# A change to a kernel

A Trainium2 kernel in raw Bass. Each change is traced through the code before it is run; then its result is given, and at the end why.

## The inputs

From the reference program:

~~~python
D_MODEL = 1024
BATCH = 1
SEQ = 512
DEPTH = 1
CTX_LEN = 256
GRID_W = 64
D_MIX = D_MODEL
D_CONV = D_MIX // 2
D_RWKV = D_MIX - D_CONV
RWKV_HEAD = 64
RWKV_HEADS = D_RWKV // RWKV_HEAD
W_LORA = 64
A_LORA = 64
G_LORA = 128
N_DIR = 2
D_FF = ((8 * D_MODEL // 3 + 127) // 128) * 128
PROJ = 3 * D_CONV + 3 * D_RWKV + W_LORA + A_LORA + G_LORA
RMS_EPS = 1e-6
GN_EPS = 64e-5
DECAY_SCALE = math.exp(-0.5)
MIX_WIDTH = D_MODEL
HG_HEADS = 4
HG_DK = 128
HG_DV = 128
HG_KEY_WIDTH = HG_HEADS * HG_DK
HG_VAL_WIDTH = HG_HEADS * HG_DV
HG_CHUNK = 64
ATT_HEADS = 8
ATT_KV_HEADS = 2
ATT_GROUP = ATT_HEADS // ATT_KV_HEADS
ATT_HD = 64
ATT_Q_WIDTH = ATT_HEADS * ATT_HD
ATT_KV_WIDTH = ATT_KV_HEADS * ATT_HD
WINDOW = 128
ATT_BLOCK = 128
HG_COLS = 2 * HG_KEY_WIDTH + 2 * HG_VAL_WIDTH
ATT_COLS = ATT_Q_WIDTH + 2 * ATT_KV_WIDTH
IN_COLS = HG_COLS + ATT_COLS
D_FF_2 = 2816
CONV_W = 3
EPS = 1e-6
_drawn_inputs = setup_inputs
def setup_inputs(seed=0):
    out = dict(first_inputs(seed))
    for name, value in second_inputs(seed + 1).items():
        if name != "x":
            out[name + "_2"] = value
    return out
def setup_inputs(seed=0):
    import zlib
    import numpy as np
    out = dict(_drawn_inputs(seed))
    spreads = {}
    factors = {'ctx': 3.706,
     'c_ctx': 8.0,
     'rw_w_up': 3.573,
     'rw_k_k': 8.0,
     'rw_k_a': 5.677,
     'rw_ln_g': 3.886,
     'rw_ln_b': 8.0,
     'ffn_conv_b': 8.0,
     'b_attn_2': 3.978,
     'hg_norm_w_2': 5.973,
     'sinks_2': 8.0,
     'norm_ffn_w_2': 3.902,
     'conv_b_2': 5.795,
     'final_norm_w_2': 2.865}
    for name, (base, spread) in spreads.items():
        noise = np.random.default_rng([zlib.crc32(name.encode()), seed]).standard_normal(out[name].shape)
        drawn = base * np.exp(spread * noise) if base else spread * noise
        out[name] = __import__('jax').numpy.asarray(drawn.astype(out[name].dtype))
    for name, factor in factors.items():
        out[name] = (out[name] * factor).astype(out[name].dtype)
    return out
~~~

## The kernel

This version passes the check below. Parts that the changes do not touch are left out, as marked.

~~~python
from contextlib import ExitStack
import numpy as np
import concourse.bass as bass
from concourse import mybir
F32 = mybir.dt.float32
F32R = mybir.dt.float32r
U32 = mybir.dt.uint32
ALU = mybir.AluOpType
ACT = mybir.ActivationFunctionType
AX = mybir.AxisListType
P = 128
D = 1024
KB = D // P
TX = 512
TC = 256
# ... lines 16 to 19 left out
GRID_W = 64
GRID_H = TX // GRID_W
# ... lines 22 to 33 left out
NQ = 8
# ... lines 35 to 78 left out
        before, upto = (t < s, t <= s) if d == 0 else (t > s, t >= s)
# ... lines 80 to 97 left out
STAGES = (("ADA1", 8, 1), ("W_IN", 8, 2), ("W_INB", 1, 3), ("W_INC", 4, 4), ("ADA2", 16, 1), ("W_OUT", 4, 2),
# ... lines 99 to 101 left out
for _name, _slots, _per in STAGES:
    SLOT[_name] = _g
    for _ in range(_slots):
# ... lines 105 to 108 left out
PIECE, FREED = {}, []
_n = 0
for _name, _slots, _per in STAGES:
    PIECE[_name] = _n
    for _ in range(_slots):
        if _name not in WHOLE:
            _n += 1 if _name.startswith("DOWN") else 2
            FREED.append(("w_lo", _n))
        else:
            FREED.append(("product", DONE[len(FREED)]))
def in_pairs(eng, n, body, peel=False):
    first = 0
    if peel:
        body(0, 0)
        body(0, 1)
        first = 1
    with eng.Fori(first, n // 2) as i:
        body(i, 0)
        body(i, 1)
    if n % 2:
        body(n // 2, 0)
def two_blocks(nc, xT, ctxT, vec, con, band, w8, w11, lora, gup, outT):
    with ExitStack() as ctx:
# ... lines 132 to 137 left out
        banks = [ctx.enter_context(nc.psum_tensor(f"bank{b}", [P, 512], F32)) for b in range(8)]
# ... lines 139 to 142 left out
        mod = sb("mod", [P, 6 * KB, 2])
        gains = sb("gains", [P, 3, KB])
# ... lines 145 to 147 left out
        rstd_c = sb("rstd_c", [P, TC])
# ... lines 149 to 158 left out
        hf_lo = overlay("hf_lo", at_h, F32R, KB, TX)
        hf_hi = overlay("hf_hi", at_h + KB * TX, F32R, KB, TX)
        at_w = at_h + 2 * KB * TX
        w_up = [overlay(f"w_up{c}", at_w + c * 2 * KB * P, F32R, 2, KB, P) for c in range(2)]
# ... lines 163 to 165 left out
        w_down = [overlay(f"w_down{c}", a, F32R, 2, HALF, P) for c, a in enumerate((at_ffn + n_ffn, at_w))]
        def low_high(name, at, at_high, n, t):
            lo = overlay(f"{name}_lo", at, F32R, n, t)
            return overlay(f"{name}_hi", at_high, F32R, n, t), lo
        def pieces(name, *at):
            return [overlay(f"{name}{c}", a, F32R, 2, KB, P) for c, a in enumerate(at)]
# ... lines 172 to 175 left out
        hc_ = low_high("hc", at_n + KB * TX, at_s + KB * TX, KB, TC)
# ... lines 177 to 185 left out
        w_of = {"W_IN": w_in, "W_INB": w_in, "W_INC": w_in, "W_OUT": w_out, "UP1": w_up, "W_IN2": w_in2,
                "W_OUT2": w_out2, "UP2": w_up}
        arena = sb("arena", [P, NARENA])
        class Area:
            def __init__(self, at=0, of=None):
                self.at, self.of = at, arena if of is None else of
            def take(self, *shape):
# ... lines 193 to 197 left out
                return a.rearrange(f"p ({names}) -> p {names}",
                                   **{f"d{i}": n for i, n in enumerate(shape)}) if len(shape) > 1 else a
        def vcol(name, *shape):
# ... lines 201 to 205 left out
            return a.rearrange(f"p ({names}) -> p {names}", **{f"d{i}": n for i, n in enumerate(shape)})
        def kcol(name, *shape):
            o, w = CON[name]
            a = k_[:, o:o + w]
            if not shape:
                return a
            names = " ".join(f"d{i}" for i in range(len(shape)))
            return a.rearrange(f"p ({names}) -> p {names}", **{f"d{i}": n for i, n in enumerate(shape)})
        def spread(a, *shape):
            return a.unsqueeze(len(a.shape)).broadcast_to([P, *shape])
        ident, ones, headones = kcol("ident"), kcol("ones"), kcol("headones")
        select = kcol("sel", 2, 2)
        quarters = kcol("sums")
        headpair = headones[:, ::HD]
        maskw, masky1 = kcol("maskw", 2, LEVELS - 1, 32), kcol("masky1", 2, 32)
        masknr, maskkr = kcol("masknr", 2, 2 * L), kcol("maskkr", 2, 2 * L)
        reset = kcol("reset")
        level = k_[:, AT_LEVEL:AT_LEVEL + NLEVEL].rearrange("p (l t) -> p l t", l=HLEV)
        hf_b = Area(at_h + KB * TX).take(KB, TX)
        sq_out2 = Area(0).take(KB, TX)
        acc_out = Area(40100).take(TX)
        acc_down = [Area(at_mix + c * TX).take(TX) for c in range(2)]
        A1 = Area()
        kv = A1.take(9, TT)
        px = A1.take(17, TX)
        kk = A1.take(4, TT)
        y_conv, rT, g_lo = px[:, 0:4], px[:, 12:16], px[:, 16]
        y_sum, bonus = px[:, 4:8], px[:, 8:12]
        kT, vT, lowT = kv[:, 0:4], kv[:, 4:8], kv[:, 8]
        staged = A1.at
        h = A1.take(KB, TX)
        hc = A1.take(KB, TC)
        ctx_sb = px[:, 0:4].rearrange("p a (b t) -> p (a b) t", b=2)
        ada_w = [Area(staged + 6144 + 2 * KB * P * g) for g in range(7)] + [Area(0)]
        ada_w = [a.take(2, KB, P) for a in ada_w]
        ada_row = Area(2 * KB * P).take(4, 4 * P)
        gates = Area(staged).take(2, 2, NC, NJ, L)
        at_scan = staged + 4 * NC * NJ * L
        kk_sq = Area(9 * TT + 4 * TX).take(NJ, TT)
        at_up = at_scan + 4 * KB * P
        up = Area(at_up).take(2, 2, 4, P)
        rkr = Area(at_up + 16 * P).take(4, TX)
        gup_sb = Area(NARENA - 4 * P).take(4 * P)
        xa = Area(0, x[:, :, :].rearrange("p k t -> p (k t)"))
        v_tok = xa.take(NC, NJ, L)
        ada_row2 = xa.take(2, P)
        stat = xa.take(TT // P, 2 * NJ)
        AS, AV = Area(at_scan), Area(4 * TT)
        class Scan:
            def __init__(self):
                self.S = AS.take(2, NJ, HD)
                self.w6 = AS.take(NJ, L)
                self.Y1 = AS.take(NJ, L)
                self.pe = AS.take(NJ, L + 1)
            def rest(self, d):
                A = AS if d else AV
                self.ktrt = A.take(3, NJ, 2 * L)
                self.nr, self.kr = (A.take(2, NJ, 2 * L) for _ in range(2))
                self.cum = A.take(NJ, L)
                self.bh, self.kh, self.X, self.Y, self.gu = (AS.take(NJ, L) for _ in range(5))
                self.w = AS.take(NJ, 32)
                self.tok = AS.take(2, NJ, L)
# ... lines 268 to 270 left out
        for d, sc in enumerate(scans):
# ... lines 272 to 274 left out
        yst, yc, ysq, y_free, y_free2, y_free3, y_rwkv = (A3.take(4, TX) for _ in range(7))
# ... lines 276 to 278 left out
        pad = [A4.take(GRID_H + 2, GRID_W + 2) for _ in range(2)]
        pad1 = [a.rearrange("p y x -> p (y x)")[:, 0:TX + 2] for a in pad]
        conv = [A4.take(TX) for _ in range(2)]
        silu = [A4.take(TX) for _ in range(2)]
        tap_w = [A4.take(10) for _ in range(2)]
# ... lines 284 to 286 left out
        kz = [A5.take(HC + TX) for _ in range(2)]
# ... lines 288 to 294 left out
        v_ch, k_ch, sT, S2, qe, ec, ke, k_tok2, v_tok2 = (A6.take(NH, HC) for _ in range(9))
        de = [A6.take(NH * HC) for _ in range(2)]
        zz = [A6.take(NH * HC) for _ in range(2)]
# ... lines 298 to 305 left out
        hi, nm, dsk, den, esk = (A6.take(NQ) for _ in range(5))
# ... lines 307 to 309 left out
        sem("product", "taken")
        sem("silu_c", "ada_row", "ada_turned", "mod", "squares", "square_sum", "mean_sq", "root", "root_mm", "sq_acc", "normed")
        sem("w_hi", "w_lo", "h_f", "h_hi", "act_hi", "act_lo")
# ... lines 313 to 327 left out
        class Steps:
            def __init__(self, eng, name):
                self.eng, self.sem, self.n, self.per, self.i = eng, s[name], 0, 0, 0
            def do(self, ins):
                ins.then_inc(self.sem, 1)
# ... lines 333 to 357 left out
        st = rstd_c[:, 0:8]
# ... lines 359 to 365 left out
        def _(sp):
            def load(g, i, src, at, used):
                if used is not None:
                    sp.wait_ge(s[used[0]], used[1])
                if src is w8:
# ... lines 371 to 376 left out
            def load_stage(name, src, at, begun=0):
                g = SLOT[name]
                _, n, per = next(st for st in STAGES if st[0] == name)
                for u in range(begun, min(2, n)):
                    load(g + u, 0, src, at + u, FREED[g + u - 2] if g > FIRST else None)
                if n > 3:
                    with sp.Fori(1, n // 2) as i:
                        for u in range(2):
                            by, n0 = FREED[g + u]
                            step = FREED[g + u + 2][1] - n0
                            load(g + u, i, src, at + u, (by, n0 - step + step * i))
# ... lines 388 to 395 left out
            sp.dma_start(ctx_sb, ctxT).then_inc(s["ctx_in"], 16)
# ... lines 397 to 404 left out
            sp.wait_ge(s["product"], DONE[SLOT["W_IN"] - 1])
# ... lines 406 to 414 left out
            sp.wait_ge(s["normed"], 6 * KB)
# ... lines 416 to 420 left out
            for k in range(0, KB, 2):
                sp.wait_ge(s["normed"], 8 * KB + k + 2)
# ... lines 423 to 425 left out
        def _(pe):
            mm = nc.tensor.matmul
            def ada_rows(w, out):
                for k in range(2):
                    for q in range(4):
                        last = mm(out[32 * q:32 * q + 32, :].rearrange("r (c m) -> r c m", c=2), siluc[:, 2 * q + k, :],
                                  w[:, :, 2 * q + k, :], start=k == 0, stop=k == 1, tile_position=(0, 32 * q))
                last.then_inc(s["product"], 1)
            def ada_sums(g):
                pe.wait_ge(s["ada_row"], g + 1)
                for m in range(2 * g, 2 * g + 2):
                    last = mm(banks[3][:, 2 * m:2 * m + 2], ada_row[:, m // 4, P * (m % 4):P * (m % 4) + P], quarters,
# ... lines 438 to 440 left out
            def sum_squares(sq, bank, t):
                for k in range(KB):
                    pe.wait_ge(s["squares"], norms[0] * KB + k + 1)
                    last = mm(bank[:, 0:t], ones, sq[:, k, :], start=k == 0, stop=k == KB - 1)
                last.then_inc(s["square_sum"], 1)
                norms[0] += 1
            def blocks_summed(sums, src, first, last):
                for b, to in enumerate(sums):
                    ins = mm(to, src[:, P * b:P * b + P], ones[:, 0:1], start=first, stop=last)
                return ins
            def sum_rest(acc, count):
                pe.wait_ge(s["sq_acc"], count)
                blocks_summed(sums_a, acc, True, False)
            def sum_last(sq, count):
                pe.wait_ge(s["squares"], count)
                blocks_summed(sums_a, sq, False, True).then_inc(s["square_sum"], 1)
            def root_spread(bank, at):
                for b in range(4):
                    last = mm(bank[:, P * b:P * b + P], st[:, at + b:at + b + 1].broadcast_to([P, P]), ident, start=True,
                              stop=True)
                last.then_inc(s["root_mm"], 1)
            def of_block(a, k):
                return a[k // 4][:, k % 4, :] if isinstance(a, list) else a[:, k, :]
            def split_product(out, w, n, hi, lo, k0, first, last, when=None):
                for k in range(n):
                    if when is not None:
                        pe.wait_ge(s[when[0]], when[1] + k + 1)
                    for m, (a, b) in enumerate(((0, lo), (1, hi), (0, hi))):
# ... lines 469 to 488 stand in the diff
                    body(0, 0)
                    body(0, 1)
                    body(1, 0)
                    before_last()
                    body(1, 1)
                else:
                    in_pairs(pe, n, body, peel=True)
            def head_sums():
                pe.wait_ge(s["head_sq"], NJ)
                pe.wait_ge(s["taken"], 27)
                for j in range(NJ):
                    for b in range(TT // P):
                        last = mm(banks[7][:, 8 * b + 2 * j:8 * b + 2 * j + 2], kk_sq[:, j, P * b:P * b + P], headpair,
                                  start=True, stop=True)
                last.then_inc(s["head_sum"], 1)
# ... lines 504 to 509 stand in the diff
                            pe.wait_ge(s[("gate_in", "val_free")[c]], 2 * i + used + u - 1)
                        first = isinstance(i, int) and i == 0 and u == 0 and c == 0
                        split_product(banks[2 * u + c][:, :], w_up[c], KB, hf_hi, hf_lo, 0, True, True,
                                      ("normed", normed) if first else None)
                        if isinstance(i, int) and i == 0 and u == 0 and beside:
                            beside[c]()
                in_pairs(pe, FB, body, peel=True)
            def ffn_down(name, taken, used):
                n0 = PIECE[name]
                def tile(i, m):
                    start = isinstance(i, int) and m == 0
                    if start:
                        pe.wait_ge(s["gate_in"], used + FB - 1)
                    else:
                        pe.wait_ge(s["taken"], taken + 2 * i + m - 1)
                    for half in range(2):
                        pe.wait_ge(s["w_lo"], 4 * i + n0 + 2 * m + half + 1)
                        split_product(banks[m][:, :], w_down[half], HALF, act_hi, act_lo, HALF * half,
                                      half == 0, half == 1, ("act_lo", used + HALF * half) if start else None)
                tile(0, 0)
                tile(0, 1)
                with pe.Fori(1, KB // 2) as i:
                    tile(i, 0)
                    tile(i, 1)
            pe.wait_ge(s["con_in"], 16)
            sum_squares(hc, banks[0], TC)
# ... lines 536 to 544 left out
            stage("W_IN", [(0, hx, TX), (1, hx, TX)], 0, normed=0)
            pe.wait_ge(s["taken"], 16)
            pe.wait_ge(s["normed"], 2 * KB)
            stage("W_INB", [(0, hx, TX), (1, hx, TX), (1, hc_, TC)], 16)
            pe.wait_ge(s["taken"], 19)
            stage("W_INC", [(0, hx, TX), (0, hc_, TC), (1, hx, TX), (1, hc_, TC)], 19, before_last=head_sums)
# ... lines 551 to 553 left out
            def tiles(out, lhs, rhs):
                for j in range(NJ):
                    for r in HALVES:
                        last = mm(out(j, r), lhs(j, r), rhs(j, r), start=True, stop=True)
                return last
            def kk_spread(j):
                if j:
                    pe.wait_ge(s["pre_out"], j)
                for b in range(TT // P):
                    out = banks[7][:, P * b:P * b + P] if b < 2 else banks[6][:, P * (b - 2):P * (b - 2) + P]
                    for e, r in enumerate(HALVES):
                        last = mm(out[r], stat[:, b, 2 * j + e:2 * j + e + 1].broadcast_to([P, HD]), ident, start=True,
                                  stop=True)
                last.then_inc(s["pre_mm"], 1)
            def gate_terms(i):
# ... lines 569 to 572 left out
                for k, (out, r) in enumerate(((w, HALVES[0]), (a, HALVES[1]))):
                    mm(out[:, :], up[r, d, k, j, :], lowT[r, TC:TT], start=True, stop=True)
                for k in range(2):
                    last = mm(c[:, TC * k:TC * k + TC], up[:, d, k, j, :], lowT[:, 0:TC], start=True, stop=True)
# ... lines 577 to 583 left out
            def bonus_sum(j):
                pe.wait_ge(s["pre_out"], NJ + NC // 2 + j - 1)
                mm(banks[6 + j % 2][:, :], headones, rkr[:, j, :], start=True, stop=True).then_inc(s["pre_mm"], 1)
            pe.wait_ge(s["taken"], TAKEN_IN)
# ... lines 588 to 611 left out
            def scores_b(q, d):
# ... lines 613 to 619 left out
                if q > 0:
                    pe.wait_ge(s[("ada_row", "mod")[d]], (8, 1)[d] + min(q, 8))
# ... lines 622 to 631 left out
            def turned(m, d):
                sc = scans[d]
                done("kr", d, m + 1)
                for k, src in enumerate((sc.bh, sc.kh)):
# ... lines 636 to 638 left out
            def state_in(n, d):
# ... lines 640 to 643 left out
                for j in range(NJ):
                    out = bank[d][3][:, L * j:L * j + L]
                    for r in HALVES:
                        mm(out[r], sc.ktrt[r, n % 3, j, 0:L], sc.S[r, n % 2, j, :], start=True, stop=False)
                    for r in HALVES:
                        last = mm(out[r], sc.kr[r, n % 2, j, 0:L], v_in[r, j, :], start=False, stop=True)
# ... lines 650 to 656 left out
            def state_terms(n, d):
# ... lines 658 to 661 left out
                for j in range(NJ):
                    out = bank[d][3][:, L * j:L * j + L]
                    for r in HALVES:
                        mm(out[r], sc.tok[r, 0, j, :], sc.gu[r, j, :], start=True, stop=False)
                    for r in HALVES:
                        last = mm(out[r], sc.tok[r, 1, j, :], v_in[r, j, :], start=False, stop=True)
                last.then_inc(s[f"ds_mm{d}"], 1)
            def results(n, d):
# ... lines 670 to 672 left out
                pe.wait_ge(s[("ada_row", "mod")[d]], (8, 1)[d] + min(n + 2, 8))
                v_in = v_tok[:, place(d, n) // L]
                for j in range(NJ):
                    out = bank[d][0][:, L * j:L * j + L]
                    for r in HALVES:
                        mm(out[r], sc.S[r, n % 2, j, :], sc.ktrt[r, n % 3, j, L:2 * L], start=True, stop=False)
                    for r in HALVES:
                        mm(out[r], v_in[r, j, :], sc.kr[r, n % 2, j, L:2 * L], start=False, stop=False)
                    for r in HALVES:
                        last = mm(out[r], sc.gu[r, j, :], sc.nr[r, n % 2, j, L:2 * L], start=False, stop=True)
# ... lines 683 to 706 left out
            def ada_parts(n):
                done("nr", 0, n + 2)
                for u in range(2):
# ... lines 710 to 712 left out
                    for k in range(KB // 2):
                        for q in range(4):
                            b = KB * (q // 2) + 4 * (q % 2) + k
                            last = mm(banks[0][32 * q:32 * q + 32, P * u:P * u + P], siluc[:, 4 * (q % 2) + k, :],
                                      w[:, b, :], start=k == 0, stop=k == KB // 2 - 1,
                                      tile_position=(0, 32 * q))
                    last.then_inc(s["product"], 1)
            def ada_select(n):
                pe.wait_ge(s["ada_row"], 8 + n + 2)
                done("nr", 1, n + 2)
                for u in range(2):
                    for c in range(2):
                        last = mm(banks[4][:, 4 * u + 2 * c:4 * u + 2 * c + 2], ada_row2[:, u, :], select[:, c, :],
# ... lines 726 to 788 left out
            for j in range(NJ):
                mm(banks[j][:, :], headones, y_sum[:, j, :], start=True, stop=True).then_inc(s["y_mean"], 1)
            for j in range(NJ):
                mm(banks[4 + j][:, :], gup_sb[:, j * P:(j + 1) * P], g_lo, start=True,
                   stop=True).then_inc(s["gate_mm"], 1)
            for j in range(NJ):
                pe.wait_ge(s["head_sq"], NJ + j + 1)
                for b in range(4):
                    last = mm(banks[0][:, 8 * b + 2 * j:8 * b + 2 * j + 2], ysq[:, j, P * b:P * b + P], headpair,
# ... lines 798 to 800 left out
            for j in range(NJ):
                for b in range(4):
                    for e, r in enumerate(HALVES):
                        last = mm(banks[j][r, P * b:P * b + P], yst[:, b, j, e:e + 1].broadcast_to([P, HD]), ident,
                                  start=True, stop=True)
                last.then_inc(s["y_root_mm"], 1)
            pe.wait_ge(s["normed"], 3 * KB)
# ... lines 808 to 816 left out
            pe.wait_ge(s["taken"], 43 + KB - 1)
# ... lines 818 to 822 left out
            mm(sums_b[3], acc_down[1][:, last_block], ones[:, 0:1], start=True, stop=False)
            mm(sums_b[3], hf_b[:, KB - 1, last_block], ones[:, 0:1], start=False,
# ... lines 825 to 828 left out
            stage("W_IN2", [(0, h2, TX), (1, h2, TX)], 51, normed=4 * KB)
            pe.wait_ge(s["taken"], 51 + 22)
            def mixer2(i):
                first = isinstance(i, int) and i == 0
# ... lines 833 to 837 left out
                for j in range(4):
                    for g in range(2):
                        last = mm(banks[4 + j][:, 256 * g:256 * g + 256], q_ch[:, j, :],
# ... lines 841 to 848 left out
                for l in range(1, HLEV + 2):
# ... lines 850 to 854 left out
                    for hd in range(NH):
                        zl = zz[l % 2].rearrange("p (h t) -> p h t", h=NH)
                        if l <= HLEV:
                            last = mm(heads(b)[:, hd, :], zl[:, hd, :], zl[:, hd, :], start=True, stop=True)
                        else:
                            last = mm(heads(b)[:, hd, :], k_ch[:, hd, :], q2d(i, hd), start=True, stop=True)
# ... lines 861 to 870 left out
                for hd in range(NH):
                    mm(heads(banks[3])[:, hd, :], v_tok2[:, hd, :], sT[:, hd, :], start=True, stop=False)
                    last = mm(heads(banks[3])[:, hd, :], S2[:, hd, :], qe[:, hd, :], start=False, stop=True)
# ... lines 874 to 882 left out
                for hd in range(NH):
                    last = mm(heads(banks[3])[:, hd, :], k_tok2[:, hd, :], v_tok2[:, hd, :], start=True, stop=True)
# ... lines 885 to 891 left out
                for j in range(4):
                    for n, (g, c) in enumerate(((0, 0), (0, 1), (1, 0), (1, 1))):
                        last = mm(heads(banks[5])[:, j, :], vz[:, g, c, :], pT[:, 4 * j + 2 * g + c, :],
# ... lines 895 to 901 left out
            with pe.Fori(1, NB) as i:
                mixer2(i)
            pe.wait_ge(s["h_S"], NB)
            for hd in range(NH):
                pe.wait_ge(s["head_sq"], 2 * NJ + hd + 1)
                mm(banks[hd][:, :], ones, sq2[:, hd, :], start=True, stop=True).then_inc(s["head_sum"], 1)
            pe.wait_ge(s["normed"], 7 * KB)
# ... lines 909 to 922 left out
        def _(se):
# ... lines 924 to 938 left out
            def high(w, g, blocks, at, used, i, step):
                slot_ready(se, g, i)
                se.wait_ge(s["product"], used + step * i)
                act_f(w[:, 0], slot_view(g)[:, at:at + blocks, :], ACT.Copy).then_inc(s["w_hi"], 1)
            def split_up(name, i, u, c):
                p0 = DONE[SLOT[name] - 1]
                used = p0 if isinstance(i, int) and i == 0 and u == 0 else p0 + 2 * u - 2 + c + 1
                high(w_of[name][c], SLOT[name] + u, KB, c * KB, used, i, 4)
            def split_down(name, i, m, half):
                p0 = DONE[SLOT[name] - 1]
                start = isinstance(i, int) and i == 0 and m == 0
                g = SLOT[name] + 2 * m + half
                slot_ready(se, g, 2 * i)
                if not (start and half == 0):
                    se.wait_ge(s["product"], p0 if start else p0 + 2 * m + half - 1 + 4 * i)
# ... lines 954 to 958 left out
            def squares_split(name, taken, to, gain=None, then=None):
                for j in range(4):
                    for c in range(2):
# ... lines 962 to 964 left out
                        elif then:
                            high(w_up[c], SLOT[then], KB, c * KB, DONE[SLOT[name] - 1], 0, 0)
                        se.wait_ge(s["taken"], taken + m + 1)
                        if gain is not None:
                            act_f(hf_hi[:, m, :], x[:, m, :], ACT.Copy, scale=gain[:, m:m + 1]).then_inc(s["h_hi"], 1)
                        act_f(to[:, m, :], x[:, m, :], ACT.Square).then_inc(s["squares"], 1)
            split_n = [0]
            def split_input(to, src, ready, count):
                for k, (a, b) in enumerate(zip(to, src)):
                    se.wait_ge(s[ready], count + k + 1)
                    act_f(a, b, ACT.Copy).then_inc(s["h_hi"], 1)
            def split_normed(shift, to=hf_hi, src=hf):
                for k in range(KB):
                    se.wait_ge(s["h_f"], split_n[0] + k + 1)
                    bias = 0.0 if shift is None else shift[:, k:k + 1]
                    act_f(to[:, k, :], src[:, k, :], ACT.Copy if shift is None else ACT.Identity,
                          bias=bias).then_inc(s["h_hi"], 1)
                split_n[0] += KB
            se.wait_ge(s["ctx_in"], 16)
            squares(ctx_sb, hc)
            se.wait_ge(s["x_in"], 16)
            squares(x, h)
            root(rstd_c[:, :])
            root(rstd[:, :])
            for g in range(8):
                if g == 7:
                    for c in range(2):
                        high(w_in[c], FIRST, KB, c * KB, 5, 0, 0)
                se.wait_ge(s["product"], g + 1)
                at = 2 * P * (g % 2)
                act_f(ada_row[:, g // 2, at:at + 2 * P], banks[4 + g % 4][:, 0:2 * P],
                      ACT.Copy).then_inc(s["ada_row"], 1)
            split_normed(mod[:, 0:8, 0], hx[0], h)
            split_normed(mod[:, 0:8, 1], hc_[0], hc)
            def take(to, bank, product, **kw):
                se.wait_ge(s["product"], product)
                act_f(to, bank, ACT.Copy, **kw).then_inc(s["taken"], 1)
            p_in = DONE[SLOT["W_IN"] - 1]
            def next_high(name, i, u, c, used, step):
                g = SLOT[name] + u + 1
                high(w_of[name][c], g, KB, c * KB, used, i, step)
            def take_x(i, u):
                for c in range(2):
                    m = 4 * i + 2 * u + c
                    next_high("W_IN", i, u, c, p_in + 2 * u + c + 1, 4)
                    take(px[:, m, :] if isinstance(i, int) else px[:, bass.ds(m, 1), :], banks[2 * u + c][:, :],
                         p_in + 4 * i + 2 * u + c + 1)
            in_pairs(se, 8, take_x)
            next_high("W_INB", 0, 0, 0, p_in + 17, 0)
            take(px[:, 16, :], banks[0][:, :], p_in + 17)
            next_high("W_INB", 0, 0, 1, p_in + 19, 0)
            take(kv[:, 0, TC:TT], banks[1][:, :], p_in + 18)
            take(kv[:, 0, 0:TC], banks[2][:, 0:TC], p_in + 19)
            def take_xc(i, u):
                for c in range(4):
                    m = 1 + 4 * i + 2 * u + c // 2
                    to = kv[:, bass.ds(m, 1), TC:TT] if c % 2 == 0 else kv[:, bass.ds(m, 1), 0:TC]
                    if c % 2 == 0 and not (isinstance(i, int) and i == 1 and u == 1):
                        next_high("W_INC", i, u, c // 2, p_in + 19 + 4 * u + c + 2, 8)
                    take(to, banks[4 * u + c][:, 0:TX if c % 2 == 0 else TC], p_in + 20 + 8 * i + 4 * u + c)
            def key_squares(j):
                act_f(kk_sq[:, j, :], kT[:, j, :], ACT.Square, scale=vcol("kk")[:, j:j + 1]).then_inc(s["head_sq"], 1)
            take_xc(0, 0)
            se.wait_ge(s["taken"], 23)
            se.wait_ge(s["conv_ready"], 1)
            for j in range(3):
                key_squares(j)
            take_xc(0, 1)
            se.wait_ge(s["taken"], 25)
            key_squares(3)
            take_xc(1, 0)
            se.wait_ge(s["head_rec"], 1)
            act_f(stat, stat, ACT.Sqrt).then_inc(s["head_root"], 1)
            take_xc(1, 1)
            se.wait_ge(s["taken"], TAKEN_IN)
            act_f(lowT[0:64, :], lowT[0:64, :], ACT.Tanh).then_inc(s["low_tanh"], 1)
            for i in range(2 * NJ):
# ... lines 1042 to 1044 left out
                for k, b in enumerate((w, a)):
# ... lines 1046 to 1059 left out
            def decay_exps(q):
                for d, sc in enumerate(scans):
# ... lines 1062 to 1068 left out
                for d, sc in enumerate(scans):
# ... lines 1070 to 1084 left out
            for n in range(-2, NC):
# ... lines 1086 to 1092 left out
                if -1 <= n < 7:
                    se.wait_ge(s["product"], DONE[SLOT["ADA2"] + 2 * (n + 1) + 1])
# ... lines 1095 to 1119 left out
            split_normed(mod[:, 3 * KB:4 * KB, 0])
            def ffn(first, up, down, taken, name):
# ... lines 1122 to 1125 left out
                def first_tap(i, u):
                    se.wait_ge(s["first_tap"], 4 * i + 2 * u + 1)
                    se.wait_ge(s["gate_in"], 2 * i + u + 1)
                    if not (isinstance(i, int) and i == 0):
# ... lines 1130 to 1132 left out
                def body(i, u, last=False):
                    start = isinstance(i, int) and i == 0
                    if not (start and first == 0):
                        se.wait_ge(s["conv"], first + 2 * i + u - 1)
                    if name == 1:
                        f0 = VEC["fcw"][0] + 10 * (2 * i + u)
                        act_f(tap_w[u], v[:, bass.ds(f0, 10)], ACT.Copy).then_inc(s["first_tap"], 1)
                        se.wait_ge(s["product"], p0 + 4 * i + 2 * u + 1)
# ... lines 1141 to 1163 left out
                with se.Fori(1, FB // 2 - 1) as i:
# ... lines 1165 to 1168 left out
                def tile(i, m, last=False):
# ... lines 1170 to 1172 left out
                    se.wait_ge(s["taken"], taken + 2 * i + m + 1)
# ... lines 1174 to 1179 left out
                with se.Fori(0, KB // 2 - 1) as i:
# ... lines 1181 to 1187 left out
            split_normed(None, h2[0], h)
# ... lines 1189 to 1191 left out
            def take2(i, u):
                for c in range(2):
                    m = 4 * i + 2 * u + c
                    next_high("W_IN2", i, u, c, p_in2 + 2 * u + c + 1, 4)
                    take(pr[:, m, :] if isinstance(i, int) else pr[:, bass.ds(m, 1), :], banks[2 * u + c][:, :],
                         p_in2 + 4 * i + 2 * u + c + 1)
            in_pairs(se, 8, take2)
            bias = vcol("batt")
            for j in range(4):
                next_high("W_IN2", 4, j // 2, j % 2, p_in2 + j + 1, 4)
                act_f(aq[:, j, :], banks[j][:, :], ACT.Identity, bias=bias[:, j:j + 1]).then_inc(s["taken"], 1)
            se.wait_ge(s["pads2"], 4)
            se.wait_ge(s["product"], p_in2 + 21)
            act_f(kz[0][0:64, HC:], banks[0][0:64, :], ACT.Identity, bias=bias[0:64, 4:5]).then_inc(s["act_step"], 1)
            act_f(kz[1][64:128, HC:], banks[0][64:128, :], ACT.Identity,
                  bias=bias[64:128, 4:5]).then_inc(s["taken"], 1)
            se.wait_ge(s["product"], p_in2 + 22)
            act_f(vp[:, HC:], banks[1][:, :], ACT.Identity, bias=bias[:, 5:6]).then_inc(s["taken"], 1)
# ... lines 1210 to 1216 left out
            def mixer2(i):
                first = isinstance(i, int) and i == 0
# ... lines 1219 to 1257 left out
            with se.Fori(1, NB) as i:
# ... lines 1259 to 1274 left out
        def _(pool):
# ... lines 1276 to 1278 left out
            pool.wait_ge(s["product"], DONE[SLOT["ADA2"] - 1])
            for d, sc in enumerate(scans):
# ... lines 1281 to 1294 left out
            for n in range(-2, NC - 2):
                q = n + 2
                for d, sc in enumerate(scans):
# ... lines 1298 to 1301 left out
                for d, sc in enumerate(scans):
# ... lines 1303 to 1306 left out
                for d, sc in enumerate(scans):
                    done("einv", d, q + 1)
                    times(sc.bh, sc.bh, sc.cum, "bh", d)
                if q >= NCC:
                    for d, sc in enumerate(scans):
# ... lines 1312 to 1314 left out
                for d, sc in enumerate(scans):
# ... lines 1316 to 1320 left out
            def accumulate(pairs, base):
                n = len(pairs)
                for k in range(1, KB - 1):
                    pool.wait_ge(s["squares"], base + n * (k + 1))
                    for e, (acc, sq) in enumerate(pairs):
                        if k > 1:
                            steps.last(n - 1 if k < KB - 2 else n - 1 - e)
                        ins = nc.gpsimd.tensor_tensor(acc, sq[:, 0, :] if k == 1 else acc, sq[:, k, :], ALU.add)
                        if k < KB - 2:
                            steps.do(ins)
                        else:
                            ins.then_inc(s["sq_acc"], 1)
            accumulate([(acc_out, hf)], 2 * KB)
            def act_low(first):
                with nc.gpsimd.Fori(0, FB // 2) as i:
# ... lines 1336 to 1342 left out
            pool.wait_ge(s["taken"], 51)
# ... lines 1344 to 1350 left out
            def mixer2(i):
                first = isinstance(i, int) and i == 0
# ... lines 1353 to 1366 left out
            pool.wait_ge(s["taken"], 73)
# ... lines 1368 to 1370 left out
            with pool.Fori(1, NB) as i:
                mixer2(i)
            accumulate([(acc_out, sq_out2)], 5 * KB)
            pool.wait_ge(s["taken"], 81)
# ... lines 1375 to 1379 left out
        def _(dve):
# ... lines 1381 to 1389 left out
            def token_means(to, sums, inc=None):
                norms[0] += 1
                dve.wait_ge(s["square_sum"], norms[0])
                for b, a in enumerate(sums):
# ... lines 1394 to 1398 left out
            def token_roots_twice():
# ... lines 1400 to 1404 left out
                for b, a in enumerate(sums_b):
# ... lines 1406 to 1412 left out
            def norm(to, src, r, gain):
                for k in range(KB):
                    V.scalar_tensor_tensor(to[:, k, :], src[:, k, :], gain[:, k:k + 1], r, ALU.mult,
                                           ALU.mult).then_inc(s["normed"], 1)
            split_n = [0]
            split_n = [0]
            def low_input(low, whole, high):
                split_n[0] += 1
                dve.wait_ge(s["h_hi"], split_n[0])
                V.tensor_tensor(low, whole, high, ALU.subtract).then_inc(s["normed"], 1)
            def norm_split(gain, shift=None, to=hf, src=x, r=rstd[:, :], parts=(hf_hi, hf_lo)):
                for k in range(KB + 1):
                    if k < KB:
                        V.scalar_tensor_tensor(to[:, k, :], src[:, k, :], gain[:, k:k + 1], r, ALU.mult,
                                               ALU.mult).then_inc(s["h_f"], 1)
                    if k > 0:
                        high, low, whole = parts[0][:, k - 1, :], parts[1][:, k - 1, :], to[:, k - 1, :]
                        if shift is None:
                            low_input(low, whole, high)
                        else:
                            split_n[0] += 1
                            dve.wait_ge(s["h_hi"], split_n[0])
                            V.scalar_tensor_tensor(low, whole, shift[:, k - 1:k], high, ALU.add,
                                                   ALU.subtract).then_inc(s["normed"], 1)
            def rooted():
                norms_done[0] += 1
                dve.wait_ge(s["root"], norms_done[0])
            def root_spread(n):
                dve.wait_ge(s["root_mm"], n)
            def low_up(name, i, u, c):
                dve.wait_ge(s["w_hi"], 4 * i + PIECE[name] + 2 * u + c + 1)
                w = w_of[name][c]
                V.tensor_tensor(w[:, 1], slot_view(SLOT[name] + u)[:, c * KB:c * KB + KB, :], w[:, 0],
                                ALU.subtract).then_inc(s["w_lo"], 1)
            def low_down(name, i, m, half):
                dve.wait_ge(s["w_hi"], 4 * i + PIECE[name] + 2 * m + half + 1)
                w = w_down[half]
                V.tensor_tensor(w[:, 1], slot_view(SLOT[name] + half, HALF), w[:, 0],
                                ALU.subtract).then_inc(s["w_lo"], 1)
            norms_done = [0]
            dve.wait_ge(s["vec_in"], 16)
            mean_square(rstd_c[:, :], banks[0], TC)
            mean_square(rstd[:, :], banks[1], TX)
            for c in range(2):
                low_up("W_IN", 0, 0, c)
            dve.wait_ge(s["ada_turned"], 1)
            V.tensor_tensor(mod[:, 0:16, :], banks[3][:, 0:32].rearrange("p (m c) -> p m c", c=2),
                            spread(vcol("adab")[:, 0:16], 16, 2), ALU.add).then_inc(s["mod"], 1)
            dve.wait_ge(s["mod"], 1)
            for c in range(2):
                steps.do(V.scalar_tensor_tensor(gains[:, c, :], mod[:, 8:16, c], 1.0, vcol("n1"), ALU.add,
                                                ALU.mult))
            steps.last()
# ... lines 1466 to 1472 stand in the diff
                        low_up(name, i, u, c)
                slot(0, 1)
                with dve.Fori(1, n // 2) as i:
                    slot(i, 0)
                    slot(i, 1)
                slot(n // 2, 0)
            def low_slot(i, u):
# ... lines 1480 to 1485 stand in the diff
            cw = vcol("conva", 3, 4)
            cb, u_, t_ = px[:, 0:4], px[:, 4:8], px[:, 8:12]
            low_slot(4, 0)
            dve.wait_ge(s["taken"], 12)
            steps.do(V.tensor_tensor(u_, u_, t_, ALU.mult))
            steps.last()
            for j in range(4):
                steps.do(V.tensor_scalar(t_[:, j, :], u_[:, j, :], cw[:, 1, j:j + 1], None, ALU.mult))
            low_slot(4, 1)
            steps.last()
            for j in range(4):
                steps.do(V.scalar_tensor_tensor(t_[:, j, 1:TX], u_[:, j, 0:TX - 1], cw[:, 0, j:j + 1],
                                                t_[:, j, 1:TX], ALU.mult, ALU.add))
            steps.last()
            for j in range(4):
                steps.do(V.scalar_tensor_tensor(t_[:, j, 0:TX - 1], u_[:, j, 1:TX], cw[:, 2, j:j + 1],
                                                t_[:, j, 0:TX - 1], ALU.mult, ALU.add))
            steps.last()
            V.tensor_tensor(cb, cb, t_, ALU.mult).then_inc(s["conv_ready"], 1)
            low_slot(5, 0)
            low_slot(5, 1)
            dve.wait_ge(s["taken"], 25)
            for j in range(NJ):
                V.scalar_tensor_tensor(rkr[:, j, :], rT[:, j, :], vcol("rk")[:, j:j + 1], kT[:, j, TC:TT], ALU.mult,
                                       ALU.mult).then_inc(s["rkr"], 1)
            low_up("W_IN", 6, 0, 0)
            low_up("W_IN", 6, 0, 1)
# ... lines 1513 to 1546 left out
            def keys(q):
                for d, sc in enumerate(scans):
# ... lines 1549 to 1552 left out
                for d, sc in enumerate(scans):
# ... lines 1554 to 1599 left out
            def state_out(n):
                for d, sc in enumerate(scans):
# ... lines 1602 to 1616 left out
            for n in range(-2, NC):
# ... lines 1618 to 1636 left out
                if ada:
                    at = 16 + 4 * (n + 1)
                    dve.wait_ge(s["ada_turned"], n + 3)
                    V.tensor_tensor(mod[:, at:at + 4, :], banks[4][:, 0:8].rearrange("p (m c) -> p m c", c=2),
                                    spread(vcol("adab")[:, at:at + 4], 4, 2), ALU.add).then_inc(s["mod"], 1)
# ... lines 1642 to 1704 left out
            def residual_tile(p0, p, m, bank, gate):
                dve.wait_ge(s["product"], p0 + p)
                xm = x[:, m, :] if isinstance(m, int) else x[:, bass.ds(m, 1), :].rearrange("p a t -> p (a t)")
                if gate is None:
                    V.tensor_tensor(xm, bank[:, :], xm, ALU.add).then_inc(s["taken"], 1)
                else:
                    V.scalar_tensor_tensor(xm, bank[:, :], mod[:, bass.ds(gate + m, 1), 0], xm, ALU.mult,
                                           ALU.add).then_inc(s["taken"], 1)
            def residual(name, gate=None, low=None, then=None):
                p0 = DONE[SLOT[name] - 1]
                def low_part(m):
                    split_n[0] += 1
                    dve.wait_ge(s["h_hi"], split_n[0])
                    V.scalar_tensor_tensor(hf_lo[:, m, :], x[:, m, :], low[:, m:m + 1], hf_hi[:, m, :], ALU.mult,
                                           ALU.subtract).then_inc(s["normed"], 1)
                for j in range(4):
                    for c in range(2):
# ... lines 1722 to 1727 left out
                        if low is not None and m > 0:
                            low_part(m - 1)
                if low is not None:
# ... lines 1731 to 1733 left out
            steps.do(V.scalar_tensor_tensor(gain2[:, :], mod[:, 4 * KB:5 * KB, 0], 1.0, vcol("n2"), ALU.add,
# ... lines 1735 to 1740 left out
            norm_split(gain2, mod[:, 3 * KB:4 * KB, 0], r=banks[4][:, :])
            def ffn(first, up, down, taps, per, gate=None, scale=None):
                p0 = DONE[SLOT[up] - 1]
                def body(i, u, last=False):
                    if not last:
                        low_up(up, i + u, 1 - u, 0)
                    if scale is not None:
                        dve.wait_ge(s["product"], p0 + 4 * i + 2 * u + 1)
# ... lines 1749 to 1760 left out
                    if scale is not None:
                        steps.do(V.tensor_tensor(silu[u], silu[u], scale, ALU.mult))
                        steps.last()
                    dve.wait_ge(s["product"], p0 + 4 * i + 2 * u + 2)
# ... lines 1765 to 1768 left out
                with dve.Fori(1, FB // 2 - 1) as i:
# ... lines 1770 to 1783 left out
                with dve.Fori(0, KB // 2 - 1) as i:
# ... lines 1785 to 1788 left out
            def taps_grid(i, u):
                to = conv[u].rearrange("p (y x) -> p y x", y=GRID_H)
                for n in range(1, 9):
                    if n > 1:
                        steps.last()
                    ins = V.scalar_tensor_tensor(to, pad[u][:, n // 3:n // 3 + GRID_H, n % 3:n % 3 + GRID_W],
                                                 tap_w[u][:, n:n + 1], to, ALU.mult, ALU.add)
                    if n < 8:
                        steps.do(ins)
                ins.then_inc(s["conv"], 1)
            def taps_causal(i, u):
# ... lines 1800 to 1802 left out
                for n in range(1, 3):
                    steps.last()
                    ins = V.scalar_tensor_tensor(conv[u], pad1[u][:, n:n + TX], v[:, bass.ds(f0 + n, 1)], conv[u],
                                                 ALU.mult, ALU.add)
                    if n < 2:
                        steps.do(ins)
                ins.then_inc(s["conv"], 1)
# ... lines 1810 to 1815 left out
            norm_split(gain2, to=h, r=banks[4][:, :], parts=h2)
# ... lines 1817 to 1824 left out
            dve.wait_ge(s["taken"], 73)
# ... lines 1826 to 1843 left out
            def mixer2(i):
                first = isinstance(i, int) and i == 0
# ... lines 1846 to 1856 left out
                steps.do(V.tensor_reduce(hi, pp, AX.X, ALU.max))
                steps.last()
                steps.do(V.tensor_tensor(hi, hi, sink_order, ALU.max))
                steps.last()
                V.tensor_scalar(nm, hi, -1.0, None, ALU.mult).then_inc(s["a_nm"], 1)
                V.tensor_tensor(dsk, sink_order, hi, ALU.subtract).then_inc(s["a_ds"], 1)
# ... lines 1863 to 1932 left out
            with dve.Fori(1, NB) as i:
# ... lines 1934 to 2040 left out
~~~

## The check

Each version is built for the chip and then run in the instruction-level simulator with its race detector on. The run must end, and the outputs must be finite and agree with the reference within bounds. A version can fail by a data race, a semaphore race, a deadlock, NaN or inf, wrong values, a read of memory that it has not written, or a refusal by the build. The simulator fills memory that was never written with NaN and refuses most reads of bytes that still belong to an earlier tile.

## Change 1, to the kernel above

~~~diff
--- before.py
+++ after.py
@@ -469,20 +469,35 @@
                         ins = mm(out, w[:, a, k, :], of_block(b, k0 + k),
                                  start=first and k == 0 and m == 0, stop=last and k == n - 1 and m == 2)
                 ins.then_inc(s["product"], 1)
+            def paired_product(outs, ws, hi, lo, normed):
+                for k in range(KB):
+                    pe.wait_ge(s["normed"], normed + k + 1)
+                    for out, w in zip(outs, ws):
+                        for m, (a, b) in enumerate(((0, lo), (1, hi), (0, hi))):
+                            ins = mm(out, w[:, a, k, :], of_block(b, k), start=k == 0 and m == 0,
+                                     stop=k == KB - 1 and m == 2)
+                        if k == KB - 1:
+                            ins.then_inc(s["product"], 1)
             def stage(name, prods, taken, normed=None, before_last=None):
                 n0 = PIECE[name]
                 n = next(st[1] for st in STAGES if st[0] == name)
                 q = len(prods)
                 def body(i, u):
                     start = isinstance(i, int) and i == 0
+                    if start and u == 0 and normed is not None:
+                        pe.wait_ge(s["w_lo"], n0 + 2)
+                        if taken > 1:
+                            pe.wait_ge(s["taken"], taken)
+                        paired_product([banks[c][:, 0:t] for c, (_, _, t) in enumerate(prods)], w_of[name],
+                                       *prods[0][1], normed)
+                        return
                     for c, (blk, (hi, lo), t) in enumerate(prods):
                         pe.wait_ge(s["w_lo"], 4 * i + n0 + 2 * u + blk + 1)
                         if not start:
                             pe.wait_ge(s["taken"], 2 * q * i + taken + q * u + c + 1 - 2 * q)
                         if before_last and (i, u, c) == (1, 1, 3):
                             pe.wait_ge(s["head_rec"], 1)
-                        split_product(banks[q * u + c][:, 0:t], w_of[name][blk], KB, hi, lo, 0, True, True,
-                                      ("normed", normed) if start and u == 0 and c == 0 and normed is not None else None)
+                        split_product(banks[q * u + c][:, 0:t], w_of[name][blk], KB, hi, lo, 0, True, True)
                 if n == 1:
                     body(0, 0)
                 elif before_last:
@@ -504,6 +519,10 @@
             def ffn_up(name, used, normed, beside=()):
                 n0 = PIECE[name]
                 def body(i, u):
+                    if isinstance(i, int) and i == 0 and u == 0 and not beside:
+                        pe.wait_ge(s["w_lo"], n0 + 2)
+                        paired_product([banks[c][:, :] for c in range(2)], w_up, hf_hi, hf_lo, normed)
+                        return
                     for c in range(2):
                         pe.wait_ge(s["w_lo"], 4 * i + n0 + 2 * u + c + 1)
                         if not (isinstance(i, int) and i == 0):
@@ -1466,7 +1485,6 @@
             rooted()
             rooted()
             norm_split(gains[:, 0], mod[:, 0:8, 0], h, x, rstd[:, :], hx)
-            norm_split(gains[:, 1], mod[:, 0:8, 1], hc, ctx_sb, rstd_c[:, :], hc_)
             def low_pieces(name, n):
                 def slot(i, u):
                     for c in range(2):
@@ -1480,6 +1498,7 @@
                 for c in range(2):
                     low_up("W_IN", i, u, c)
             low_slot(0, 1)
+            norm_split(gains[:, 1], mod[:, 0:8, 1], hc, ctx_sb, rstd_c[:, :], hc_)
             with dve.Fori(1, 4) as i:
                 low_slot(i, 0)
                 low_slot(i, 1)
~~~

### Trace

1. The diff, hunk by hunk.
 - PE, new `paired_product`: for each k it waits `normed`, then issues three matmuls into each of the outs. It increments `product` once per out at k = 7.
 - PE, `stage.body`: the i=0, u=0 trip with `normed` set waits `w_lo >= n0 + 2`, waits `taken` if it is above 1, calls `paired_product` on banks 0 and 1, and returns. The old `("normed", normed)` argument disappears from the remaining `split_product` call; on the other trips it was `None` already.
 - PE, `ffn_up.body`: the same for the first trip when `beside` is empty (banks 0 and 1, `w_up`).
 - DVE: `norm_split(gains[:, 1], ..., hc, ctx_sb, ...)` moves from before `low_pieces` to after `low_slot(0, 1)`. It touches `hc`, `hc_`, `h_f`, `h_hi` and `normed`.

2. `paired_product` counts. For W_IN, prods are `(0, hx, TX), (1, hx, TX)`, so there are two outs of 512 fp32, one bank each. The groups are interleaved but lie in different banks. On k=0, m=0 each has `start=True`, and the Trainium skill's PSUM page puts the cleared zero region at the one bank written, so neither group clears the other's bits. Each stops at k=7, m=2. `product` rises by 2, as it did from two `split_product` calls. The order within a k (high weight with low input, low with high, high with high) is unchanged, so the sums are the same.

3. Weights for that trip. `w_lo >= n0 + 2` covers pieces 0 and 1, which come from `low_up("W_IN", 0, 0, c)`. The matmul reads `w[:, 0]` too. That was written by ACT's `high`, and `low_up` waits `w_hi` before it increments `w_lo`, so this read is covered as well.

4. Are banks 0 and 1 free at that trip? They were last read by `mean_square(rstd_c[:, :], banks[0], TC)` and `mean_square(rstd[:, :], banks[1], TX)` on DVE. The `rooted()` waits and the h norms follow from those results, and PE now waits for `normed >= 1` before its first matmul. The W_IN call passes `taken = 0`, so there is no extra wait, and the old trip had none either. This closes on the `normed` wait.

5. Input halves. `normed` k+1 is posted by the low-part instruction on DVE, which itself waited on `h_hi` k+1. The high part of block k is therefore complete as well. This closes.

6. Now the moved norm on DVE. The new order is: `low_up("W_IN", 0, 0, c)` for c = 0, 1 (printed earlier), the mod and gains work, `norm_split(... h ...)`, `low_slot(0, 1)`, `norm_split(... hc ...)`, then `Fori(1, 4)`. Does `low_slot(0, 1)` depend on anything that now needs the later hc norm?

7. `low_slot(0, 1)` calls `low_up("W_IN", 0, 1, c)`, whose first line is `dve.wait_ge(s["w_hi"], 4 * i + PIECE[name] + 2 * u + c + 1)`. With i=0, u=1 this asks for PIECE + 3, then PIECE + 4. PIECE["W_IN"] must be 0: the passing `low_up("W_IN", 0, 0, c)` can only be met by the two `high` calls ACT makes at g == 7, which give `w_hi` = 1 and 2. So the waits are for 3 and 4.

8. Who posts `w_hi` = 3? `high` runs on ACT only. After the g == 7 pair, ACT's printed program is contiguous:
 - the rest of the ADA1 loop;
 - `split_normed(mod[:, 0:8, 0], hx[0], h)`;
 - `split_normed(mod[:, 0:8, 1], hc_[0], hc)`;
 - definitions only;
 - `in_pairs(se, 8, take_x)`, whose `next_high("W_IN", 0, 0, 0, p_in + 1, 4)` is the third `high`.
 So `w_hi` = 3 comes after both `split_normed` calls.

9. ACT's second `split_normed` starts with `split_n[0] = 8` and waits `se.wait_ge(s["h_f"], split_n[0] + k + 1)`, so for k=0 it waits `h_f >= 9`. `h_f` is incremented in `norm_split` on DVE, once per k < 8. After the h norm the value is 8. The ninth increment belongs to the moved hc norm.

10. By hand, then:
 - DVE finishes the h norm (`h_f` = 8, `normed` = 8) and reaches `w_hi >= 3` with `w_hi` = 2.
 - ACT finishes the first `split_normed` (`h_hi` = 8) and reaches `h_f >= 9` with `h_f` = 8.
 - PE runs `paired_product` and posts p_in + 1 and p_in + 2. Its next trip (0, 1) waits `w_lo >= 3` with `w_lo` = 2.
 - DVE cannot reach the hc norm before `w_hi` = 3, and ACT cannot reach the third `high` before `h_f` = 9. The cycle is closed.

11. Can another producer break the cycle? In the printed lines `h_f` is incremented nowhere but in `norm_split`, and `w_hi` nowhere but in `high`. `squares` and `root` on ACT have their bodies left out, but they run before the g loop, where a `w_hi` increment would break the 1-and-2 counts the passing code needs. In the old order DVE issued both norms before `low_slot(0, 1)`, so ACT got through its sixteen `h_f` waits first. That property is exactly what the move removes.

12. Remaining places, briefly. W_IN2 starts with `taken = 51` and waits for it explicitly, and its `normed` base is 4*KB. The `ffn_up` shortcut posts two `product` increments like the old trip and waits `w_lo` n0 + 2. W_INB's `normed >= 2 * KB` needs the hc norm, which the stall never lets run. None of these is met before the stall.

13. Weighing. The cycle between DVE (`w_hi >= 3`, ahead of the hc norm) and ACT (`h_f >= 9`, ahead of the third `high`) holds on every schedule, because both waits sit in fixed program order. It comes early, before the second W_IN product. No race or wrong value was found ahead of it, and the paired matmuls look sound. The forecast is that the kernel stops for ever just after the first pair of W_IN products.

Verdict before the run: it deadlocks (chance of passing: 2 in 100).

### Result

The version deadlocked.

~~~text
DeadlockException: Deadlock detected!
simulate(): machine quiescent with 60 timeline(s) still parked — deadlock:
  core 0 I-10436: parked on SemWait { wait: SyncWait { sync_type: semaphore, id: 104, ant_name: Some("con_in2"), wait_mode: sem_ge_imm, wait_value: Some(16), wait_reg: None }, receive_overhead_ns: 8 }
  core 0 I-10955: parked on SemWait { wait: SyncWait { sync_type: semaphore, id: 124, ant_name: Some("w_hi"), wait_mode: sem_ge_imm, wait_value: Some(3), wait_reg: None }, receive_overhead_ns: 7 }
  core 0 I-13699: parked on SemWait { wait: SyncWait { sync_type: semaphore, id: 125, ant_name: Some("w_lo"), wait_mode: sem_ge_reg, wait_value: None, wait_reg: Some("SP_tmp_67") }, receive_overhead_ns: 0 }
[cut]
~~~

## Trying a fix

Step 10 found this cycle: the parked `w_hi` wait for 3 is the Vector engine's in `low_slot(0, 1)`. The repair must post `w_hi` 3 and 4 before ACT's `h_f >= 9`, yet keep the px takes after it: `ctx_sb` aliases `px[:, 0:4]`. The message is cut.

~~~diff
--- before.py
+++ after.py
@@ -1015,5 +1015,4 @@
                       ACT.Copy).then_inc(s["ada_row"], 1)
             split_normed(mod[:, 0:8, 0], hx[0], h)
-            split_normed(mod[:, 0:8, 1], hc_[0], hc)
             def take(to, bank, product, **kw):
                 se.wait_ge(s["product"], product)
@@ -1026,8 +1025,12 @@
                 for c in range(2):
                     m = 4 * i + 2 * u + c
-                    next_high("W_IN", i, u, c, p_in + 2 * u + c + 1, 4)
+                    if not (isinstance(i, int) and i == 0 and u == 0):
+                        next_high("W_IN", i, u, c, p_in + 2 * u + c + 1, 4)
                     take(px[:, m, :] if isinstance(i, int) else px[:, bass.ds(m, 1), :], banks[2 * u + c][:, :],
                          p_in + 4 * i + 2 * u + c + 1)
-            in_pairs(se, 8, take_x)
+            for c in range(2):
+                next_high("W_IN", 0, 0, c, p_in + c + 1, 0)
+            split_normed(mod[:, 0:8, 1], hc_[0], hc)
+            in_pairs(se, 8, take_x, peel=True)
             next_high("W_INB", 0, 0, 0, p_in + 17, 0)
             take(px[:, 16, :], banks[0][:, :], p_in + 17)
~~~

The first products need only the h norm, so ACT can post `w_hi` 3 and 4, DVE passes `low_slot(0, 1)` and posts `h_f` 9 to 16. Only then do takes overwrite `ctx_sb`. Peeling and the guard leave the `w_hi` and `taken` totals unchanged. The risk is a left-out dependence, perhaps in `slot_ready`, or a fault at W_IN2 or UP2 that the stall hid; a pass is likely. Chance of passing: 80 in 100.

The patched version passed the check.

The pass confirms that the stall is gone and that no fault behind it fails the check; the patched version was not run on a chip. The patch cures the cycle and keeps the later hc norm and the paired products. The first `take_x` copies still stand behind the hc split. "must post" is too strong: putting the hc norm back ahead of `low_slot(0, 1)` would also break this cycle, at the cost of that move; that version was not run.

## Why change 1 failed

The rule, from the code, is that each queue meets its waits in program order, so two queues never move when each stands at a wait whose only increment the other posts after the wait at which it stands. In the original kernel both norms preceded `low_slot(0, 1)`, so ACT could pass both splits before DVE asked for more weights. A chip would hang too: the hang page of the Trainium skill names unsatisfiable semaphore waits as a cause.

The trace in hindsight. The forecast was right, by the real cause; steps 7 to 10 decided it.

The phrase "before the second W_IN product" in step 13 is false if it means that the second product is never posted. `paired_product` posts p_in + 1 and p_in + 2, so the third product is the first that never comes, as step 10 and the same step's last sentence have it.

Step 7 inferred `PIECE["W_IN"]` = 0 with `WHOLE` left out; the printed wait value agrees with it. Step 4 rests on the left-out body of `mean_square`. Step 11 rests on the left-out bodies of `squares` and `root`, and the result supports it. The failing run did not settle whether `paired_product` is sound, but the patched version keeps it and passes.

To carry over. When a block that feeds another engine is moved behind a wait on its own engine, list the other engine's program order and check that the increment waited for does not lie, directly or through a further engine, behind a wait for the moved block. If the consumer is then reordered too, check which buffer its earlier writes now overwrite.
